# A change to a kernel

A Trainium2 kernel in raw Bass. Each change is traced through the code before it is run; then its result is given, and at the end why.

## The inputs

From the reference program:

~~~python
D_MODEL = 1024
BATCH = 1
SEQ = 256
DEPTH = 2
N_MIXERS = 2
PLE_DIM = 256
FFN_HIDDEN = ((8 * D_MODEL // 3 + 255) // 256) * 256
DA_HEADS = 8
DA_HEAD_DIM = D_MODEL // (2 * DA_HEADS)
Q_BLOCK = 128
NA_HEADS = 16
NA_HEAD_DIM = D_MODEL // NA_HEADS
GRID_W = 64
NA_KR = 8
NA_KC = 16
NORM_EPS = 1e-6
SUBLN_EPS = 1e-5
N_HEADS = 16
HEAD_DIM = D_MODEL // N_HEADS
HD = N_HEADS * HEAD_DIM
D_FF = ((8 * D_MODEL + 3 * 256 - 1) // (3 * 256)) * 256
BLOCK_Q = 128
N_A = DEPTH // 2
N_B = DEPTH - N_A
EPS = 1e-6
_drawn_inputs = setup_inputs
def setup_inputs(seed=0):
    out = dict(first_inputs(seed))
    for name, value in second_inputs(seed + 1).items():
        if name != "x":
            out[name + "_2"] = value
    return out
def setup_inputs(seed=0):
    import zlib
    import numpy as np
    out = dict(_drawn_inputs(seed))
    spreads = {}
    factors = {'norm_ple': 5.791,
     'da_lambda_k1': 8.0,
     'da_lambda_q2': 8.0,
     'na_b_qkv': 3.836,
     'attn_norm_g_2': 2.789,
     'shared_norm_g_2': 3.397,
     'shared_b_f_2': 5.372,
     'shared_k_norm_g_2': 8.0,
     'fox_q_norm_g_2': 8.0,
     'ple_norm_g_2': 8.0}
    for name, (base, spread) in spreads.items():
        noise = np.random.default_rng([zlib.crc32(name.encode()), seed]).standard_normal(out[name].shape)
        drawn = base * np.exp(spread * noise) if base else spread * noise
        out[name] = __import__('jax').numpy.asarray(drawn.astype(out[name].dtype))
    for name, factor in factors.items():
        out[name] = (out[name] * factor).astype(out[name].dtype)
    return out
~~~

## The kernel

This version passes the check below. Parts that the changes do not touch are left out, as marked.

~~~python
from contextlib import ExitStack
import math
import concourse.bass as bass
from concourse import mybir
F32 = mybir.dt.float32
F32R = mybir.dt.float32r
BF16 = mybir.dt.bfloat16
ALU = mybir.AluOpType
ACT = mybir.ActivationFunctionType
AX_X = mybir.AxisListType.X
P = 128
S = 256
T = S // P
D = 1024
KB = D // P
F = 2816
GC_COLS = 256
NG = F // GC_COLS
PD = 256
HG = 4
L_DA, L_NA, L_SB, L_FX = range(4)
LAYERS = 4
SCALE = 0.125
LAM_INIT = 0.8 - 0.6 * math.exp(-0.3 * 0)
MASKED = -1e30
EPS = 1e-6
SUB_EPS = 1e-5
RING = 6
AHEAD = RING - 1
U_QKV = 0
QK_UNITS, V_UNITS = KB // 2, KB // 4
GROUP_UNITS = QK_UNITS + V_UNITS
U_WO = U_QKV + HG * GROUP_UNITS
U_GU0 = U_WO + KB
U_FFN = U_GU0 + 4
U_PROJ_A = U_FFN + 6 * (NG - 1)
U_DOWN_LAST = U_PROJ_A + 1
U_PROJ_B = U_DOWN_LAST + 2
U_GATE = U_PROJ_B + 1
UNITS = U_GATE + KB
G_WO, G_DOWN, G_GATE, GROUPS = 4, 5, 6, 7
def count(labels):
    return {x: n + 1 for n, x in enumerate(labels)}
STEPS = [["evacqk"], ["turnqk"], ["scores0", "evacv"], ["scores1", "post0"], ["post1", "turnp0"],
         ["pv0", "turnp1"], ["pv1"], ["turno"]]
STEPS_FX = [["evacqk"], [], ["turnqk", "evacv"], ["scores0"], ["scores1", "post0"], ["turnp0", "post1"],
            ["pv0", "turnp1"], ["pv1"], ["turno"]]
def steps(L, s):
    table = STEPS_FX if L == L_FX else STEPS
    found = []
    for j in range(HG):
        r = s - GROUP_UNITS * j - QK_UNITS
        if 0 <= r < len(table):
            found += [(name, j) for name in table[r]]
    return found
def first_things(s):
    return s % GROUP_UNITS == QK_UNITS if s < U_WO else s in (U_WO, U_GU0)
def keys(L, t):
    return P if L >= L_SB and t == 0 else S
def p_blocks(L, t):
    n = keys(L, t) // P
    if L == L_DA:
        return [(0, b, k) for b in range(2) for k in range(n)]
    return [(q, b, k) for q in range(2) for b in range(2) for k in range(n)]
def turn_events():
    ev = []
    for L in range(LAYERS):
        for s in range(UNITS):
            if s == 0:
                ev += [("x", L, 0, q) for q in range(4)]
            if L == L_FX and s == 1:
                ev.append(("flog", L))
            if L == L_FX and s == 3:
                ev.append(("flogT", L))
            if L == L_FX and s == 4:
                ev.append(("fcum", L))
            for name, j in steps(L, s):
                if name == "turnqk":
                    ev += [("qk", L, j, t) for t in range(T)]
                elif name.startswith("turnp"):
                    t = int(name[-1])
                    ev += [("p", L, j, t, n) for n in range(len(p_blocks(L, t)) // 4)]
                elif name.startswith("pv"):
                    ev.append(("pv", L, j, int(name[-1])))
                elif name == "turno":
                    ev.append(("o", L, j))
            if s == U_GU0:
                ev += [("x", L, 1, q) for q in range(4)]
            if s == U_GU0 + 2:
                ev.append(("side", L))
            if U_FFN <= s < U_PROJ_A and (s - U_FFN) % 6 == 1:
# ... lines 92 to 94 left out
            if s == U_GATE:
                ev += [("x", L, 2, q) for q in range(4)]
    return ev
EV_LIST = turn_events()
EV = {x: n for n, x in enumerate(EV_LIST)}
SPLIT = count([x for x in EV_LIST if x[0] in ("x", "o", "g", "side")])
NORMS = [(L, n) for L in range(2) for n in range(3)] + [(1, 3)] + [(L, n) for L in range(2, 4) for n in range(3)]
NORM = count(NORMS)
ATT = count([(L, j, t) for L in range(LAYERS) for j in range(HG) for t in range(T)])
SOFT = count([(L, j, t) for L in (L_DA, L_NA, L_FX) for j in range(HG) for t in range(T)])
GAIN_MIX, GAIN_FFN, GAIN_PLE = [0, 8, 48, 56], [16, 24, 64, 72], [32, 40, 80, 88]
GAIN_SHARED, GAIN_SUB, GAIN_K, GAIN_Q, GAIN_ROWS = 96, 104, 105, 106, 107
def halves(q):
    return q // 2, q % 2
# ... lines 109 to 128 left out
def build(nc, a, out):
    ctx = ExitStack()
    with ctx:
        def sb(name, shape, dt=F32):
            return ctx.enter_context(nc.sbuf_tensor(name, shape, dt))
        def ps(name, shape):
            return ctx.enter_context(nc.psum_tensor(name, shape, F32))
        def sem(name):
            return ctx.enter_context(nc.semaphore(name))
# ... lines 138 to 191 left out
        rpb_dram = nc.dram_tensor("rpb_scratch", (120, 2, 31), F32, kind="Internal").ap()
        nfc_dram = nc.dram_tensor("nfc_scratch", (16, S), F32, kind="Internal").ap()
# ... lines 194 to 227 left out
        def acc_wait(eng, L, g, b, last):
            if g < HG:
                done, own = 2 * g + b // 2 + 1, b % 2 == 0
            else:
                done, own = 2 * HG + 3 * (g - HG) + b + 1, b < 3
            if own:
                eng.wait_ge(acc_done, (2 * HG + 3 * (GROUPS - HG)) * L + done)
            else:
                eng.wait_ge(unit_done, UNITS * L + last + 1)
        def wait_out(eng, e):
            eng.wait_ge(turn_out[e % 2], e // 2 + 1)
        def rs(L, n, t):
            i = NORM[(L, n)] - 1
            return rstd[:, i, t:t + 1]
# ... lines 242 to 244 left out
        def gate_up(L):
            if L < 2:
                return a["ffn_w_gate"][L], a["ffn_w_up"][L], 0
            return a["ffn_w_gu_2"][L - 2], a["ffn_w_gu_2"][L - 2], F
# ... lines 249 to 254 left out
        def _(sp):
            def load(u, parts, turns=0):
                if not isinstance(turns, int) or u >= RING:
                    sp.wait_ge(lo_done, turns * 6 + (u - RING + 1))
                for dst, src, n in parts:
                    sp.dma_start(dst, src).then_inc(weights_in[u % RING], 16 * n)
            def rows(w, kb, c0, c1):
                return w[kb * P:(kb + 1) * P, c0:c1]
            def gu_parts(L, u, b, c0):
                gate, up, at = gate_up(L)
                dst = raw[:, u % RING, :].rearrange("p (k s c) -> p s k c", k=2, s=2)
                parts = []
                for sx, (w, off) in enumerate(((gate, 0), (up, at))):
                    src = w[2 * b * P:(2 * b + 2) * P, bass.ds(c0 + off, GC_COLS)]
                    parts.append((dst[:, sx], src.rearrange("(k p) c -> p k c", p=P), 1))
                return parts
# ... lines 271 to 298 left out
                def proj_parts(u, half):
                    dst = raw[:, u % RING, :].rearrange("p (k c) -> p k c", k=2)
                    return [(dst, proj_w[L][:, half * 512:half * 512 + 512].rearrange("(k p) c -> p k c", p=P), 2)]
# ... lines 302 to 318 left out
        def _(pool):
            links = [0]
            def link(ins):
                links[0] += 1
                ins.then_inc(pool_link, 1)
                pool.wait_ge(pool_link, links[0])
# ... lines 325 to 361 left out
            def rms(dst, src, n, width, eps, ready):
                link(pool.tensor_scalar(dst, src, 1.0 / width, eps, ALU.mult, ALU.add))
                pool.tensor_tensor(dst, dst, powm[:, 0:n], ALU.pow).then_inc(ready, 1)
            def norm(L, n):
                i = NORM[(L, n)] - 1
                pool.wait_ge(ss_ready, 2 * (i + 1))
                rms(rstd[:, i, :], ss[:, i, :], 2, D, EPS, rstd_ready)
            def load_side(L):
                if L:
                    pool.wait_ge(turned, EV[("side", L - 1)] + 1)
                pool.dma_start(side[:, :, :], side_x[L].rearrange("(t p) c -> p t c", p=P)).then_inc(side_in, 16)
            def forget_bias(j):
                src = bias[:, 1, j, :].rearrange("p (x c) -> p x c", c=S)
                dst = bias[:, 0, j, :].rearrange("p (x c) -> p x c", c=S)
                m = incl[:, :].unsqueeze(1).to_broadcast([P, 4, P])
                pool.tensor_tensor(dst[:, :, 0:P], src[:, :, 0:P], m, ALU.add)
                pool.tensor_tensor(src[:, :, P:S], src[:, :, P:S], m, ALU.add).then_inc(bias_ready, 1)
            def load_nab(j):
                src = a["na_b_qkv"].rearrange("a (s c) -> a s c", s=3)[:, :, j * 256:j * 256 + 256]
                pool.dma_start(nab[:, j % 2, :].rearrange("p (s c) -> p s c", s=3),
                               src.to_broadcast([P, 3, 256])).then_inc(nab_in[j % 2], 16)
            for L in range(LAYERS):
                load_side(L)
                norm(L, 0)
                if L == L_FX:
                    pool.wait_ge(nfc_ready, 1)
                    pool.dma_start(nfc_dram[:, :], nfcT).then_inc(nfc_store, 16)
# ... lines 389 to 391 left out
                        .then_inc(nfc_load, 16)
                    pool.wait_ge(nfc_load, 16)
                    forget_bias(0)
                for s in range(U_GU0):
                    if L == L_NA and s < U_WO and s % GROUP_UNITS == 0:
                        j = s // GROUP_UNITS
                        if j >= 2:
                            pool.wait_ge(bank_out[3], GROUPS * L + j - 1)
                        load_nab(j)
                    for name, j in steps(L, s):
                        if L == L_FX and name == "evacqk":
                            for t in range(T):
                                pool.wait_ge(sh_ready, 2 * j + t + 1)
                                rms(r_h[:, t, :], ss_h[:, t, :], 8, 64, EPS, rh_ready)
                            if j + 1 < HG:
                                forget_bias(j + 1)
                        if L == L_DA and name.startswith("pv"):
                            t = int(name[-1])
                            pool.wait_ge(so_ready, 2 * j + t + 1)
                            rms(r_o[:, t, :], ss_o[:, t, :], 2, 128, SUB_EPS, ro_ready)
                norm(L, 1)
                if L == L_DA:
                    pool.wait_ge(rpb_store, 16)
                    pool.wait_ge(z_ready, ATT[(L_DA, HG - 1, T - 1)])
                    for t in range(T):
                        for r2 in range(2):
                            for j in range(HG):
                                for x in range(4):
                                    par, blk = x // 2, x % 2
# ... lines 421 to 436 left out
        def _(act):
            links = [0]
            def link(ins):
                links[0] += 1
                ins.then_inc(act_link, 1)
                act.wait_ge(act_link, links[0])
# ... lines 443 to 466 left out
            def split(u, parts, turns=0):
                act.wait_ge(weights_in[u % RING], turns * 32 + 32 * (u // RING + 1))
                if not isinstance(turns, int) or u >= RING:
                    act.wait_ge(unit_done, turns * 6 + (u - RING + 1))
                for c0, c1, g in parts:
                    scale = 1.0 if g is None else gain[:, g:g + 1]
                    ins = act.activation(whi[:, u % RING, c0:c1], raw[:, u % RING, c0:c1], ACT.Copy, scale=scale)
                ins.then_inc(hi_done, 1)
            def split_ahead(L, s):
                u = UNITS * L + s + AHEAD
                if u < LAYERS * UNITS:
                    split(u, unit_parts(u // UNITS, u % UNITS))
            def norm(L, n):
                i = NORM[(L, n)] - 1
                for t in range(T):
                    if 2 * i + t:
                        act.wait_ge(ss_ready, 2 * i + t)
                    act.activation(junk[:, :], h[:, t, :], ACT.Square, accum_out=ss[:, i, t:t + 1])\
                        .then_inc(ss_ready, 1)
            def turn_x(L, n):
                for q in range(4):
                    hf, t = halves(q)
                    e = EV[("x", L, n, q)]
                    act.wait_ge(turned, e + 1)
                    act.activation(xhi[:, 4 * hf:4 * hf + 4, t * P:(t + 1) * P],
                                   tb[e % 2][:, :].rearrange("p (k c) -> p k c", k=4), ACT.Copy).then_inc(turn_hi, 1)
                norm(L, n)
            def attention(L, name, j):
                t = int(name[-1]) if name[-1] in "01" else 0
                B = j % 2
                kk = keys(L, t)
                zt = z[:, t, :].rearrange("p (x c) -> p x c", c=S)[:, :, 0:kk]
                if name == "evacqk":
                    if L == L_NA:
                        return
                    act.wait_ge(rstd_ready, NORM[(L, 0)])
                    for t in range(T):
                        acc_wait(act, L, j, t, GROUP_UNITS * j + QK_UNITS - 1)
                        act.activation(qkv[:, B, t, 0:512], acc[t][:, :], ACT.Copy, scale=rs(L, 0, t))\
                            .then_inc(bank_out[t], 1)
                    if L == L_FX:
                        for t in range(T):
                            act.wait_ge(bank_out[t], GROUPS * L + j + 1)
                            act.activation(nab[:, t, 0:512], qkv[:, B, t, 0:512], ACT.Square).then_inc(sq_ready, 1)
                elif name == "turnqk":
                    for t in range(T):
                        e = EV[("qk", L, j, t)]
                        act.wait_ge(turned, e + 1)
                        src = tb[e % 2][:, :].rearrange("p (k c) -> p k c", k=4)
                        dst = qkT[:, :, t * P:(t + 1) * P]
                        if L == L_FX:
                            act.activation(dst[:, 0:2], src[:, 0:2], ACT.Copy, scale=gain[:, GAIN_Q:GAIN_Q + 1])
                            ins = act.activation(dst[:, 2:4], src[:, 2:4], ACT.Copy,
                                                 scale=gain[:, GAIN_K:GAIN_K + 1])
                        else:
                            ins = act.activation(dst, src, ACT.Copy)
                        ins.then_inc(turn_out[e % 2], 1)
                elif name.startswith("scores"):
                    if L == L_SB:
                        act.wait_ge(z_ready, ATT[(L, j, t)])
                        tmp = aT[:, t, :].rearrange("p (x c) -> p x c", c=S)[:, :, 0:kk]
                        act.activation(tmp, zt, ACT.Sigmoid, scale=-1.0)
                        act.activation(zt, zt, ACT.Sigmoid).then_inc(sp_ready, 1)
                    else:
                        if L == L_FX:
                            act.wait_ge(mx_ready, 2 * j + t + 1)
                        else:
# ... lines 534 to 537 left out
                        ins.then_inc(e_ready, 1)
                elif name.startswith("turnp"):
                    e = EV[("p", L, j, t, 0)]
                    act.wait_ge(turned, e + 1)
                    act.activation(aT[:, t, 0:512], tb[e % 2][:, :], ACT.Copy).then_inc(turn_out[e % 2], 1)
                elif name.startswith("pv"):
                    e = EV[("pv", L, j, t)]
                    if L == L_DA:
                        act.wait_ge(turned, e + 1)
                        for x in range(2):
                            ins = act.activation(aT[:, t, x * P:(x + 1) * P], tb[e % 2][:, x * P:(x + 1) * P], ACT.Square,
                                                 accum_out=ss_o[:, t, x:x + 1])
                        ins.then_inc(so_ready, 1)
                    if L == L_SB:
                        act.wait_ge(turned, e + 1)
                        act.activation(o[:, t, :], tb[e % 2][:, 0:256], ACT.Copy).then_inc(turn_out[e % 2], 1)
                elif name == "turno":
                    e = EV[("o", L, j)]
                    act.wait_ge(turned, e + 1)
                    act.activation(ohi[:, 2 * j:2 * j + 2, :], tb[e % 2][:, :].rearrange("p (k c) -> p k c", k=2),
                                   ACT.Copy).then_inc(turn_hi, 1)
            def hidden_sig(L, t, g):
                act.activation(aT[:, 0, t * 256:t * 256 + 256], sc[:, t, 0:256], ACT.Sigmoid, scale=rs(L, 1, t))\
                    .then_inc(sig_done, 1)
            act.wait_ge(gains_ready, 1)
            for u in range(AHEAD):
                split(u, unit_parts(0, u))
            for L in range(LAYERS):
                base = UNITS * L
                for s in range(U_FFN):
                    if s == 0:
                        turn_x(L, 0)
                    if s == U_GU0:
                        turn_x(L, 1)
                    if not first_things(s):
                        split_ahead(L, s)
                    for name, j in steps(L, s):
                        attention(L, name, j)
                    if L == L_DA and s == 0:
                        act.wait_ge(gains_ready, 2)
                    if L == L_DA and s == 2:
                        act.wait_ge(lam_dot, 2)
                        act.activation(lam[:, 2:4], lam[:, 0:2], ACT.Exp).then_inc(lam_exp, 1)
                    if L == L_SB and s == 2:
                        act.wait_ge(wf_g, 1)
                        act.activation(wfhi[:, :, :], wfg[:, :, :], ACT.Copy).then_inc(wf_hi, 1)
                    if L == L_FX and s == 2:
                        wait_out(act, EV[("flog", L)])
                        link(act.activation(f2[:, :, :], f[:, :, :], ACT.Abs))
                        link(act.activation(f2[:, :, :], f2[:, :, :], ACT.Exp, scale=-1.0))
                        act.activation(f2[:, :, :], f2[:, :, :], ACT.Ln, bias=1.0).then_inc(f_sp, 1)
                    if s == U_GU0 + 2:
                        e = EV[("side", L)]
                        act.wait_ge(turned, e + 1)
                        act.activation(phi[:, :, :], tb[e % 2][:, :].rearrange("p (k c) -> p k c", k=2), ACT.Copy)\
                            .then_inc(turn_hi, 1)
                    if first_things(s):
                        split_ahead(L, s)
                g0 = 13 * L
                act.wait_ge(rstd_ready, NORM[(L, 1)])
                act.wait_ge(gu_done, g0 + 1)
                hidden_sig(L, 0, 0)
                act.wait_ge(unit_done, base + U_GU0 + 4)
                hidden_sig(L, 1, 0)
                def ffn_body(i, peeled):
                    for b in range(6):
                        if b == 1:
                            for t in range(T):
                                e = EV[("g", L, 0, t)]
                                act.wait_ge(turned, i * 2 + (e + 1))
                                act.activation(ghi[:, :, t * P:(t + 1) * P],
                                               tb[e % 2][:, 0:256].rearrange("p (k c) -> p k c", k=2),
                                               ACT.Copy).then_inc(turn_hi, 1)
                        if b == 4:
                            act.wait_ge(gu_done, i + (g0 + 2))
                            hidden_sig(L, 0, i)
                            act.wait_ge(unit_done, i * 6 + (base + U_FFN + 4))
                            hidden_sig(L, 1, i)
                        if peeled:
                            split_ahead(L, U_FFN + 6 * i + b)
                        else:
                            u = base + U_FFN + b + AHEAD
                            split(u, unit_parts(L, U_FFN + b + AHEAD), i)
                with act.Fori(0, NG - 2) as i:
# ... lines 622 to 654 left out
        def _(dve):
            links = [0]
            def link(ins):
                links[0] += 1
                ins.then_inc(dve_link, 1)
                dve.wait_ge(dve_link, links[0])
            def split(u, parts, turns=0):
                dve.wait_ge(hi_done, turns * 6 + (u + 1))
                for c0, c1, g in parts:
                    w, hi, lo = (x[:, u % RING, c0:c1] for x in (raw, whi, wlo))
                    if g is None:
                        ins = dve.tensor_tensor(lo, w, hi.bitcast(F32), ALU.subtract)
                    else:
                        ins = dve.scalar_tensor_tensor(out=lo, in0=w, scalar=gain[:, g:g + 1],
                                                       in1=hi.bitcast(F32), op0=ALU.mult, op1=ALU.subtract)
                ins.then_inc(lo_done, 1)
            def split_ahead(L, s):
                u = UNITS * L + s + AHEAD
                if u < LAYERS * UNITS:
                    split(u, unit_parts(u // UNITS, u % UNITS))
            def lo_half(label, lo, hi, src, e, turns=0, per=0):
                dve.wait_ge(turn_hi, turns * per + SPLIT[label])
                dve.tensor_tensor(lo, src, hi.bitcast(F32), ALU.subtract).then_inc(turn_out[e % 2], 1)
            def turn_x(L, n):
                for q in range(4):
                    hf, t = halves(q)
                    e = EV[("x", L, n, q)]
                    at = (slice(None), slice(4 * hf, 4 * hf + 4), slice(t * P, (t + 1) * P))
                    lo_half(("x", L, n, q), xlo[at], xhi[at],
                            tb[e % 2][:, :].rearrange("p (k c) -> p k c", k=4), e)
            def add_to_h(L, g, last):
                for q in range(4):
                    hf, t = halves(q)
                    acc_wait(dve, L, g, q, last)
                    hq = h[:, t, hf * 512:hf * 512 + 512]
                    dve.tensor_tensor(hq, acc[q][:, :], hq, ALU.add).then_inc(bank_out[q], 1)
            def scores(L, j, t):
                kk = keys(L, t)
                zt = z[:, t, :].rearrange("p (x c) -> p x c", c=S)[:, :, 0:kk]
# ... lines 694 to 696 left out
                elif L in (L_NA, L_SB):
                    dve.wait_ge(bias_ready, HG + T)
                elif L == L_FX:
                    dve.wait_ge(bias_ready, HG + T + j + 1)
                dve.wait_ge(scores_done, ATT[(L, j, t)])
                if L == L_SB:
# ... lines 703 to 743 left out
            def attention(L, name, j):
                t = int(name[-1]) if name[-1] in "01" else 0
                B = j % 2
                if name in ("evacqk", "evacv"):
                    dve.wait_ge(rstd_ready, NORM[(L, 0)])
                    half, c0, c1 = (0, 0, 512) if name == "evacqk" else (1, 512, 768)
                    if L == L_NA:
                        dve.wait_ge(nab_in[B], 16 * (j // 2 + 1))
                        for t in range(T):
                            b = 2 * half + t
                            acc_wait(dve, L, j, b, GROUP_UNITS * j + (GROUP_UNITS if half else QK_UNITS) - 1)
                            dve.scalar_tensor_tensor(out=qkv[:, B, t, c0:c1], in0=acc[b][:, 0:c1 - c0],
                                                     scalar=rs(L, 0, t), in1=nab[:, B, c0:c1], op0=ALU.mult,
                                                     op1=ALU.add).then_inc(bank_out[b], 1)
                    elif half:
                        for t in range(T):
                            acc_wait(dve, L, j, 2 + t, GROUP_UNITS * (j + 1) - 1)
                            dve.tensor_scalar(qkv[:, B, t, c0:c1], acc[2 + t][:, 0:256], rs(L, 0, t), None,
                                              ALU.mult).then_inc(bank_out[2 + t], 1)
                    if L == L_FX and not half:
                        for t in range(T):
                            dve.wait_ge(sq_ready, 2 * j + t + 1)
                            dve.tensor_reduce(ss_h[:, t, :], nab[:, t, 0:512].rearrange("p (x c) -> p x c", c=64),
                                              AX_X, ALU.add).then_inc(sh_ready, 1)
                elif name == "turnqk" and L == L_FX:
                        for t in range(T):
                            dve.wait_ge(rh_ready, 2 * j + t + 1)
                            x = qkv[:, B, t, 0:512].rearrange("p (x c) -> p x c", c=64)
                            dve.tensor_tensor(x, x, r_h[:, t, :].unsqueeze(2).to_broadcast([P, 8, 64]), ALU.mult)\
                                .then_inc(qk_ready, 1)
                elif name == "scores0":
                    scores(L, j, 0)
                elif name == "scores1":
                    scores(L, j, 1)
                elif name.startswith("post"):
                    after_exp(L, j, t)
                elif name.startswith("turnp"):
                    if ("p", L, j, t, 1) in EV:
                        e = EV[("p", L, j, t, 1)]
                        dve.wait_ge(turned, e + 1)
                        dve.tensor_copy(aT[:, t, 512:1024], tb[e % 2][:, :]).then_inc(turn_out[e % 2], 1)
                elif name.startswith("pv"):
                    e = EV[("pv", L, j, t)]
                    src = tb[e % 2]
                    if L == L_DA:
                        dve.wait_ge(ro_ready, 2 * j + t + 1)
                        dve.tensor_tensor(o[:, t, :].rearrange("p (x c) -> p x c", x=2),
# ... lines 791 to 804 left out
            def hidden(L, wait_base, turns=0, per=0):
                for t in range(T):
                    sg = aT[:, 0, t * 256:t * 256 + 256]
                    dve.wait_ge(sig_done, turns * per + (wait_base + t + 1))
                    dve.scalar_tensor_tensor(out=sg, in0=sc[:, t, 256:512], scalar=rs(L, 1, t), in1=sg,
                                             op0=ALU.mult, op1=ALU.mult).then_inc(gmid, 1)
                for t in range(T):
                    sg = aT[:, 0, t * 256:t * 256 + 256]
                    dve.wait_ge(gmid, turns * per + (wait_base + t + 1))
                    dve.scalar_tensor_tensor(out=aT[:, 1, t * 256:t * 256 + 256], in0=sc[:, t, 0:256],
                                             scalar=rs(L, 1, t), in1=sg, op0=ALU.mult, op1=ALU.mult)\
                        .then_inc(gu_out, 1)
# ... lines 817 to 826 left out
            dve.wait_ge(gains_ready, 2)
            for u in range(1, AHEAD):
                split(u, unit_parts(0, u))
            for L in range(LAYERS):
                base = UNITS * L
                for s in range(U_FFN):
                    if s == 0:
                        turn_x(L, 0)
                    if s == U_GU0:
                        add_to_h(L, G_WO, U_GU0 - 1)
                        turn_x(L, 1)
                    if not first_things(s):
                        split_ahead(L, s)
                    for name, j in steps(L, s):
                        attention(L, name, j)
                    if L == L_DA and s == 1:
                        dve.wait_ge(misc_in, 16 * 7)
                        for i in range(2):
                            dve.tensor_tensor_reduce(out=lam_in[:, 2 * i, :], in0=lam_in[:, 2 * i, :],
                                                     in1=lam_in[:, 2 * i + 1, :], scale=1.0, scalar=0.0,
                                                     op0=ALU.mult, op1=ALU.add, accum_out=lam[:, i:i + 1])\
                                .then_inc(lam_dot, 1)
                    if L == L_DA and s == 3:
                        dve.wait_ge(lam_exp, 1)
                        link(dve.tensor_tensor(lam[:, 0:1], lam[:, 3:4], lam[:, 2:3], ALU.subtract))
                        link(dve.tensor_scalar(lam[:, 1:2], lam[:, 0:1], -LAM_INIT, None, ALU.add))
                    if L == L_SB and s == 1:
                        dst = wfg[:, :, :].rearrange("p k (j q b) -> p q (k j) b", q=2, b=2)
                        src = wf[:, :, :].rearrange("p k (j b q) -> p q (k j) b", q=2, b=2)
# ... lines 856 to 860 left out
                        ins.then_inc(wf_g, 1)
                    if L == L_SB and s == 3:
                        dve.wait_ge(wf_hi, 1)
                        dve.tensor_tensor(wflo[:, :, :], wfg[:, :, :], wfhi[:, :, :].bitcast(F32), ALU.subtract)\
                            .then_inc(wf_ready, 1)
                    if L == L_FX and s == 1:
# ... lines 867 to 876 left out
                        ins.then_inc(turn_out[e % 2], 1)
                    if L == L_FX and s == 2:
                        dve.wait_ge(f_sp, 1)
                        link(dve.tensor_scalar(f[:, :, :], f[:, :, :], 0.0, 1.0 / SCALE, ALU.min, ALU.mult))
                        dve.scalar_tensor_tensor(out=f2[:, :, :], in0=f2[:, :, :], scalar=1.0 / SCALE,
                                                 in1=f[:, :, :], op0=ALU.mult, op1=ALU.subtract).then_inc(f_ready, 1)
                    if L == L_FX and s == 3:
                        e = EV[("flogT", L)]
                        dve.wait_ge(turned, e + 1)
# ... lines 886 to 888 left out
                        dve.tensor_tensor_scan(nfcT, ones_sb[0:16, 0:1].to_broadcast([16, S]), fT, 0.0, ALU.mult, ALU.add)\
                            .then_inc(nfc_ready, 1)
                    if L == L_FX and s == 4:
                        e = EV[("fcum", L)]
                        dve.wait_ge(turned, e + 1)
                        ins = dve.tensor_scalar(nfc[:, :, :], tb[e % 2][:, 0:32].rearrange("p (t c) -> p t c", t=T),
                                                SCALE, None, ALU.mult)
                        ins.then_inc(turn_out[e % 2], 1)
                        wait_out(dve, e)
                    if s == U_GU0 + 2:
                        e = EV[("side", L)]
                        lo_half(("side", L), plo[:, :, :], phi[:, :, :],
                                tb[e % 2][:, :].rearrange("p (k c) -> p k c", k=2), e)
                    if first_things(s):
                        split_ahead(L, s)
                dve.wait_ge(rstd_ready, NORM[(L, 1)])
                hidden(L, 2 * NG * L)
                def ffn_body(i, peeled):
                    for b in range(6):
                        if b == 1:
                            for t in range(T):
                                e = EV[("g", L, 0, t)]
                                at = (slice(None), slice(None), slice(t * P, (t + 1) * P))
                                lo_half(("g", L, 0, t), glo[at], ghi[at],
                                        tb[e % 2][:, 0:256].rearrange("p (k c) -> p k c", k=2), e, i, 2)
                        if b == 4:
                            hidden(L, 2 * NG * L + 2, i, 2)
                        if peeled:
                            split_ahead(L, U_FFN + 6 * i + b)
                        else:
                            split(base + U_FFN + b + AHEAD, unit_parts(L, U_FFN + b + AHEAD), i)
                with dve.Fori(0, NG - 2) as i:
                    ffn_body(i, False)
                ffn_body(NG - 2, True)
                for s in range(U_PROJ_A, UNITS):
                    if s == U_PROJ_A:
                        for t in range(T):
                            e = EV[("g", L, NG - 1, t)]
                            at = (slice(None), slice(None), slice(t * P, (t + 1) * P))
                            lo_half(("g", L, NG - 1, t), glo[at], ghi[at],
                                    tb[e % 2][:, 0:256].rearrange("p (k c) -> p k c", k=2), e)
# ... lines 930 to 956 left out
        def _(pe):
            def use(e, turns=0):
                if e >= 2:
                    pe.wait_ge(turn_out[e % 2], turns + e // 2)
            def ready(u, turns=0):
                pe.wait_ge(lo_done, turns * 6 + (u + 1))
            def three(dst, xh, xl, wh, wl, first, last):
                pe.matmul(dst, xh, wh, start=first, stop=False)
                pe.matmul(dst, xh, wl, start=False, stop=False)
                return pe.matmul(dst, xl, wh, start=False, stop=last)
# ... lines 967 to 996 left out
            def gu_unit(L, s, b, turns=0):
                u = UNITS * L + s
                ready(u, turns)
                for t in range(T):
                    if b == 0:
                        if s == U_GU0:
                            pe.wait_ge(z_ready, ATT[(L, HG - 1, T - 1)])
                        else:
                            pe.wait_ge(gu_out, turns * 2 + (2 * NG * L + t + 1))
# ... lines 1006 to 1028 left out
            def turn(e, blocks, width=P):
                for n, src in enumerate(blocks):
                    rows, cols = src.shape[0], src.shape[1]
                    ins = pe.transpose(tb[e % 2][0:cols, n * rows:(n + 1) * rows], src, ident[0:rows, 0:rows])
                ins.then_inc(turned, 1)
            def turn_x(L, n, h_ready):
                for q in range(4):
                    hf, t = halves(q)
                    e = EV[("x", L, n, q)]
                    use(e)
                    h_ready(q)
                    turn(e, [h[:, t, (4 * hf + k) * P:(4 * hf + k + 1) * P] for k in range(4)])
            def attention(L, name, j):
                t = int(name[-1]) if name[-1] in "01" else 0
                B = j % 2
                if name == "turnqk":
                    for t in range(T):
                        e = EV[("qk", L, j, t)]
                        use(e)
                        if L == L_FX:
                            pe.wait_ge(qk_ready, 2 * j + t + 1)
                        else:
                            pe.wait_ge(bank_out[t], GROUPS * L + j + 1)
                        turn(e, [qkv[:, B, t, k * P:(k + 1) * P] for k in range(4)])
                elif name.startswith("scores"):
                    for tt in range(T):
                        wait_out(pe, EV[("qk", L, j, tt)])
                    n = ATT[(L, j, t)] - 1
                    if n:
                        pe.wait_ge(z_ready, n)
                    if L and j == 0 and t == 0:
                        pe.wait_ge(proj_out, 4 * L)
                    kk = keys(L, t)
                    for q in range(2):
                        for b in range(2):
                            ins = pe.matmul(sc[:, q, b * S:b * S + kk], qkT[64 * q:64 * q + 64, b, t * P:(t + 1) * P],
                                            qkT[64 * q:64 * q + 64, 2 + b, 0:kk], start=True, stop=True)
                    ins.then_inc(scores_done, 1)
                elif name.startswith("turnp"):
                    if L == L_DA:
                        pe.wait_ge(a_ready, 2 * j + t + 1)
                    elif L == L_SB:
                        pe.wait_ge(arg_ready, 2 * j + t + 1)
                    else:
                        pe.wait_ge(e_ready, SOFT[(L, j, t)])
                    blocks = p_blocks(L, t)
                    for n in range(len(blocks) // 4):
                        e = EV[("p", L, j, t, n)]
                        use(e)
                        turn(e, [z[:, t, q * 512 + b * 256 + k * P:q * 512 + b * 256 + (k + 1) * P]
                                 for q, b, k in blocks[4 * n:4 * n + 4]])
                elif name.startswith("pv"):
                    e = EV[("pv", L, j, t)]
                    use(e)
                    blocks = p_blocks(L, t)
                    for n in range(len(blocks) // 4):
                        wait_out(pe, EV[("p", L, j, t, n)])
                    nk = keys(L, t) // P
                    for kt in range(nk):
                        pe.wait_ge(bank_out[2 + kt], GROUPS * L + j + 1)
                    for n, (q, b, k) in enumerate(blocks):
                        w = P if L == L_DA else 64
                        c = b * P + (0 if L == L_DA else 64 * q)
                        ins = pe.matmul(tb[e % 2][:, c:c + w], aT[:, t, n * P:(n + 1) * P],
                                        qkv[:, B, k, 512 + c:512 + c + w], start=(k == 0), stop=(k == nk - 1))
                    ins.then_inc(turned, 1)
                elif name == "turno":
                    e = EV[("o", L, j)]
                    use(e)
                    for t in range(T):
                        wait_out(pe, EV[("pv", L, j, t)])
                    turn(e, [o[:, t, k * P:(k + 1) * P] for k in range(2) for t in range(T)])
            def turn_g(L, g, wait, turns=0):
                for t in range(T):
                    e = EV[("g", L, g, t)]
                    use(e, turns)
                    pe.wait_ge(gu_out, turns * 2 + (wait + t + 1))
                    turn(e, [aT[:, 1, t * 256 + k * P:t * 256 + (k + 1) * P] for k in range(2)])
            def down_unit(L, s, b, g, first, last, turns=0):
                if b == 0:
                    for t in range(T):
                        e = EV[("g", L, g, t)]
                        pe.wait_ge(turn_out[e % 2], turns + (e // 2 + 1))
                wide_unit(L, s, b, ghi, glo, first, last, G_DOWN, [(0, 512), (512, 1024)], turns)
# ... lines 1113 to 1119 left out
            for L in range(LAYERS):
                def h_start(q):
                    if L == 0:
                        pe.wait_ge(x_in, 32)
                    elif L == 2:
                        pe.wait_ge(fin_ready, q + 1)
                    else:
                        pe.wait_ge(bank_out[q], GROUPS * L)
                for s in range(U_FFN):
                    if s == 0:
                        turn_x(L, 0, h_start)
                    if s == U_GU0:
                        turn_x(L, 1, lambda q: pe.wait_ge(bank_out[q], GROUPS * L + G_WO + 1))
                    if L == L_FX and s == 1:
                        e = EV[("flog", L)]
                        use(e)
# ... lines 1136 to 1143 left out
                        ins.then_inc(turned, 1)
                    if L == L_FX and s == 3:
                        e = EV[("flogT", L)]
                        use(e)
                        pe.wait_ge(f_ready, 1)
                        turn(e, [f2[:, t, :] for t in range(T)])
                    if L == L_FX and s == 4:
                        e = EV[("fcum", L)]
                        use(e)
                        pe.wait_ge(nfc_ready, 1)
                        turn(e, [nfcT[:, t * P:(t + 1) * P] for t in range(T)])
                    for name, j in steps(L, s):
                        attention(L, name, j)
                    if s == U_GU0 + 2:
                        e = EV[("side", L)]
                        use(e)
                        pe.wait_ge(side_in, 16 * (L + 1))
                        turn(e, [side[:, t, k * P:(k + 1) * P] for k in range(2) for t in range(T)])
                    if s < U_WO:
                        if s in (0, 2):
                            for q in range(2):
                                wait_out(pe, EV[("x", L, 0, q + s)])
                        qkv_unit(L, s)
                    elif s < U_GU0:
                        kb = s - U_WO
                        wait_out(pe, EV[("o", L, kb // 2)])
                        wide_unit(L, s, kb, ohi, olo, kb == 0, kb == KB - 1, G_WO, [(0, 512), (512, 1024)])
                    else:
                        if s in (U_GU0, U_GU0 + 2):
                            for q in range(2):
                                wait_out(pe, EV[("x", L, 1, q + (2 if s > U_GU0 else 0))])
                        gu_unit(L, s, s - U_GU0)
                def ffn_body(i, first):
                    for b in range(4):
                        if b == 1:
                            turn_g(L, 0, 2 * NG * L, i)
                        gu_unit(L, U_FFN + b, b, i)
                    for b in range(2):
                        down_unit(L, U_FFN + 4 + b, b, 0, first and b == 0, False, i)
# ... lines 1183 to 1196 left out
_INS = ['x', 'p', 'norm_mix', 'norm_ffn', 'norm_ple', 'norm_final', 'da_w_qkv', 'da_w_o', 'da_lambda_q1',
# ... lines 1198 to 1202 left out
def kernel(**inputs):
# ... lines 1204 to 1209 left out
    for name in _INS:
        x = _np.ascontiguousarray(inputs[name])
        arrays[f"in_{name}"] = x
        args[name] = nc.dram_tensor(f"in_{name}", x.shape, _mybir.dt.from_np(x.dtype), kind="ExternalInput").ap()
    out = nc.dram_tensor("out", (1, S, D), _mybir.dt.float32, kind="ExternalOutput").ap()
# ... lines 1215 to 1218 left out
~~~

## The check

Each version is built for the chip and then run in the instruction-level simulator with its race detector on. The run must end, and the outputs must be finite and agree with the reference within bounds. A version can fail by a data race, a semaphore race, a deadlock, NaN or inf, wrong values, a read of memory that it has not written, or a refusal by the build. The simulator fills memory that was never written with NaN and refuses most reads of bytes that still belong to an earlier tile. The race detector takes semaphore waits and drains, with what follows from them, as order. Queue order serves between TensorE's matmuls and transposes, except in the row-tile case below; on another engine it does not order a compute instruction's write after an earlier compute instruction's read, whatever the distance. It also counts as data races, when nothing orders them, two engines on one PSUM bank and 32-partition quadrant, reads included; two matmuls from different row tiles of one tiling mode into one bank and quadrant; and two Pool instructions in which different Q7 cores both read or both write the same 16 partitions, the cores being counted from each operand's start partition. A wait on an engine's compute instruction covers its earlier compute instructions. Most reads of SBUF or PSUM bytes last written under another tensor's name are refused, padding included.

## Change 1, to the kernel above

~~~diff
--- before.py
+++ after.py
@@ -26,7 +26,7 @@
 EPS = 1e-6
 SUB_EPS = 1e-5
 RING = 6
-AHEAD = RING - 1
+AHEAD = RING - 2
 U_QKV = 0
 QK_UNITS, V_UNITS = KB // 2, KB // 4
 GROUP_UNITS = QK_UNITS + V_UNITS
@@ -41,20 +41,43 @@
 G_WO, G_DOWN, G_GATE, GROUPS = 4, 5, 6, 7
 def count(labels):
     return {x: n + 1 for n, x in enumerate(labels)}
-STEPS = [["evacqk"], ["turnqk"], ["scores0", "evacv"], ["scores1", "post0"], ["post1", "turnp0"],
-         ["pv0", "turnp1"], ["pv1"], ["turno"]]
-STEPS_FX = [["evacqk"], [], ["turnqk", "evacv"], ["scores0"], ["scores1", "post0"], ["turnp0", "post1"],
-            ["pv0", "turnp1"], ["pv1"], ["turno"]]
-def steps(L, s):
-    table = STEPS_FX if L == L_FX else STEPS
+PE_STEPS = {
+    L_DA: [["evacqk"], ["turnqk"], ["scores0"], ["scores1"], [], ["turnp0"], ["pv0", "turnp1"], ["pv1"], ["turno"]],
+    L_NA: [["evacqk"], ["turnqk"], ["scores0"], ["scores1"], ["turnp0"], ["pv0", "turnp1"], ["pv1"], ["turno"]],
+    L_SB: [["evacqk"], ["turnqk"], ["scores0"], ["scores1"], [], ["turnp0"], ["pv0", "turnp1"], ["pv1"], ["turno"]],
+    L_FX: [["evacqk"], [], ["turnqk"], ["scores0"], ["scores1"], ["turnp0"], ["pv0", "turnp1"], ["pv1"], ["turno"]],
+}
+ACT_STEPS = {
+    L_DA: [["evacqk"], ["turnqk"], [], ["exp0"], ["exp1"], ["turnp0"], ["|", "pv0", "turnp1"], ["pv1"], ["turno"]],
+    L_NA: [["evacqk"], ["turnqk"], [], ["exp0"], ["turnp0", "exp1"], ["|", "turnp1"], [], ["turno"]],
+    L_SB: [["evacqk"], ["turnqk"], [], ["exp0"], ["exp1"], ["turnp0"], ["|", "pv0", "turnp1"], ["pv1"], ["turno"]],
+    L_FX: [["evacqk"], [], ["turnqk"], [], ["exp0"], ["turnp0", "exp1"], ["|", "turnp1"], [], ["turno"]],
+}
+DVE_STEPS = {
+    L_DA: [["|"], ["|"], ["scores0"], ["scores1", "evacv"], ["post0"], ["post1"], ["|", "turnp1", "pv0"], ["|", "pv1"],
+           ["turno"]],
+    L_NA: [["evacqk"], ["|"], ["scores0"], ["scores1", "evacv"], ["turnp0", "post0"],
+           ["pv0", "|", "turnp1", "post1"], ["pv1"], ["turno"]],
+    L_SB: [["|"], ["|"], ["scores0"], ["scores1", "evacv"], ["post0"], ["post1", "turnp0"], ["|", "turnp1", "pv0"],
+           ["pv1"], ["turno"]],
+    L_FX: [["evacqk"], ["headnorm"], ["|"], ["scores0", "evacv"], ["scores1"], ["turnp0", "post0"],
+           ["pv0", "|", "turnp1", "post1"], ["pv1"], ["turno"]],
+}
+def steps(tables, L, s):
     found = []
     for j in range(HG):
         r = s - GROUP_UNITS * j - QK_UNITS
-        if 0 <= r < len(table):
-            found += [(name, j) for name in table[r]]
+        if 0 <= r < len(tables[L]):
+            found += [(name, j) for name in tables[L][r]]
     return found
-def first_things(s):
-    return s % GROUP_UNITS == QK_UNITS if s < U_WO else s in (U_WO, U_GU0)
+def around_split(tables, L, s):
+    before, after = [], []
+    for j in range(HG):
+        names = [x for x, g in steps(tables, L, s) if g == j]
+        at = names.index("|") if "|" in names else len(names)
+        before += [(x, j) for x in names[:at]]
+        after += [(x, j) for x in names[at + 1:]]
+    return before, after
 def keys(L, t):
     return P if L >= L_SB and t == 0 else S
 def p_blocks(L, t):
@@ -74,7 +97,7 @@
                 ev.append(("flogT", L))
             if L == L_FX and s == 4:
                 ev.append(("fcum", L))
-            for name, j in steps(L, s):
+            for name, j in steps(PE_STEPS, L, s):
                 if name == "turnqk":
                     ev += [("qk", L, j, t) for t in range(T)]
                 elif name.startswith("turnp"):
@@ -398,7 +421,7 @@
                         if j >= 2:
                             pool.wait_ge(bank_out[3], GROUPS * L + j - 1)
                         load_nab(j)
-                    for name, j in steps(L, s):
+                    for name, j in steps(PE_STEPS, L, s):
                         if L == L_FX and name == "evacqk":
                             for t in range(T):
                                 pool.wait_ge(sh_ready, 2 * j + t + 1)
@@ -521,7 +544,7 @@
                         else:
                             ins = act.activation(dst, src, ACT.Copy)
                         ins.then_inc(turn_out[e % 2], 1)
-                elif name.startswith("scores"):
+                elif name.startswith("exp"):
                     if L == L_SB:
                         act.wait_ge(z_ready, ATT[(L, j, t)])
                         tmp = aT[:, t, :].rearrange("p (x c) -> p x c", c=S)[:, :, 0:kk]
@@ -569,9 +592,11 @@
                         turn_x(L, 0)
                     if s == U_GU0:
                         turn_x(L, 1)
-                    if not first_things(s):
-                        split_ahead(L, s)
-                    for name, j in steps(L, s):
+                    before, after = around_split(ACT_STEPS, L, s)
+                    for name, j in before:
+                        attention(L, name, j)
+                    split_ahead(L, s)
+                    for name, j in after:
                         attention(L, name, j)
                     if L == L_DA and s == 0:
                         act.wait_ge(gains_ready, 2)
@@ -591,8 +616,6 @@
                         act.wait_ge(turned, e + 1)
                         act.activation(phi[:, :, :], tb[e % 2][:, :].rearrange("p (k c) -> p k c", k=2), ACT.Copy)\
                             .then_inc(turn_hi, 1)
-                    if first_things(s):
-                        split_ahead(L, s)
                 g0 = 13 * L
                 act.wait_ge(rstd_ready, NORM[(L, 1)])
                 act.wait_ge(gu_done, g0 + 1)
@@ -765,7 +788,7 @@
                             dve.wait_ge(sq_ready, 2 * j + t + 1)
                             dve.tensor_reduce(ss_h[:, t, :], nab[:, t, 0:512].rearrange("p (x c) -> p x c", c=64),
                                               AX_X, ALU.add).then_inc(sh_ready, 1)
-                elif name == "turnqk" and L == L_FX:
+                elif name == "headnorm":
                         for t in range(T):
                             dve.wait_ge(rh_ready, 2 * j + t + 1)
                             x = qkv[:, B, t, 0:512].rearrange("p (x c) -> p x c", c=64)
@@ -835,9 +858,11 @@
                     if s == U_GU0:
                         add_to_h(L, G_WO, U_GU0 - 1)
                         turn_x(L, 1)
-                    if not first_things(s):
-                        split_ahead(L, s)
-                    for name, j in steps(L, s):
+                    before, after = around_split(DVE_STEPS, L, s)
+                    for name, j in before:
+                        attention(L, name, j)
+                    split_ahead(L, s)
+                    for name, j in after:
                         attention(L, name, j)
                     if L == L_DA and s == 1:
                         dve.wait_ge(misc_in, 16 * 7)
@@ -899,8 +924,6 @@
                         e = EV[("side", L)]
                         lo_half(("side", L), plo[:, :, :], phi[:, :, :],
                                 tb[e % 2][:, :].rearrange("p (k c) -> p k c", k=2), e)
-                    if first_things(s):
-                        split_ahead(L, s)
                 dve.wait_ge(rstd_ready, NORM[(L, 1)])
                 hidden(L, 2 * NG * L)
                 def ffn_body(i, peeled):
@@ -1152,7 +1175,7 @@
                         use(e)
                         pe.wait_ge(nfc_ready, 1)
                         turn(e, [nfcT[:, t * P:(t + 1) * P] for t in range(T)])
-                    for name, j in steps(L, s):
+                    for name, j in steps(PE_STEPS, L, s):
                         attention(L, name, j)
                     if s == U_GU0 + 2:
                         e = EV[("side", L)]
~~~

### Trace

1. The diff, hunk by hunk.
 - `AHEAD` goes from 5 to 4. It touches the prologue splits, `split_ahead`, the loop body of `ffn_body`, and the counts `hi_done` and `lo_done`.
 - One `STEPS`/`STEPS_FX` pair becomes `PE_STEPS`, `ACT_STEPS` and `DVE_STEPS`. `first_things` goes and `around_split` comes, dividing each group's items at "|".
 - `turn_events` takes `PE_STEPS`, so event numbers, the `tb` parity and `turn_out` are renumbered.
 - Pool uses `PE_STEPS`.
 - ACT's "scores" branch is renamed "exp". ACT's step loop now runs before, split, after, and the late split is removed.
 - DVE's "turnqk" for `L_FX` becomes "headnorm". The DVE loop changes likewise and its late split goes.
 - PE takes `PE_STEPS`.

2. Constants: `GROUP_UNITS` = 6, `QK_UNITS` = 4, `U_WO` = 24, `U_GU0` = 32, `U_FFN` = 36, `U_PROJ_A` = 96, `UNITS` = 108. For group j, r = s − 6j − 4. Tables have 8 or 9 rows, so rows 6, 7 and 8 of j fall on rows 0, 1 and 2 of j+1. The last item is at s = 22 + 8 = 30, below 32.

3. Does `AHEAD` = 4 break the weight ring? The prologue splits units 0..3 and step s splits u = s + 4. ACT waits `unit_done >= u - RING + 1` = s − 1, so unit s − 2 must be finished, which is looser than before. The sync queue's load wait depends on u only. In the loop, u = base + 36 + b + 4 + 6i; with i up to 8 and b up to 5 the largest in-layer unit is 93, below 96. The six-unit period keeps the slot fixed as six units pass per trip. `unit_parts` is partly left out and is not judged. The ring counts hold.

4. Names: does every table entry reach a branch? ACT "exp0" matches `name.startswith("exp")`. DVE "headnorm" is matched exactly. "|" is dropped by `names[at + 1:]` and never reaches `attention`. Pool still finds "evacqk" and "pv" in `PE_STEPS`. No operand changes, so legality is unaffected.

5. Order within one step. `around_split` collects all groups' "before" items, then the split, then all "after" items. For `L_DA`:
 - ACT row 7 is `["pv1"]`, row 1 is `["turnqk"]`; neither has "|", so both precede the split.
 - DVE row 7 is `["|", "pv1"]`, so `pv1` follows the split. DVE row 1 is `["|"]`.
 - PE at that step runs `pv1` of j, then `turnqk` of j+1.
 Question: can ACT finish `turnqk` before its split when DVE frees the `tb` bank only after its own split?

6. Event numbers in layer 0. x: 0..3. Group 0: qk 4 and 5 at s = 5; p0 = 6 at s = 9 (DA has four blocks, one event); pv0 = 7 and p1 = 8 at s = 10; pv1 = 9 at s = 11. Group 1's qk are 10 and 11, also at s = 11. The left-out lines of `turn_events` come after the FFN condition and add no events here.

7. Earlier trips first.
 - s = 5: ACT's `turnqk` of group 0 waits for events 4 and 5; these use x events 2 and 3, freed at s = 0 by DVE's `turn_x`, which precedes its split. It closes.
 - s = 9: p0 = 6 needs event 4 out, from ACT at s = 5. It closes if DVE's `post0`, in row 4 at s = 8, feeds `a_ready`; `after_exp` is partly left out.
 - s = 10: ACT does `evacqk` of group 1, waiting on unit 9, which PE completes without step 10. Then it splits u = 14, then `pv0`, `turnp1`. DVE splits u = 14, whose `hi_done` ACT gives before its `pv0`, and then does `pv0`. PE's p1 = 8 needs event 6 out. No circle here.

8. s = 11.
 - PE: `pv1` (9) has `use(9)`, needing event 7 out, which DVE gives at s = 10. It turns. Then qk 10: `use(10)` waits `turn_out[0] >= 5`, the even events 0, 2, 4, 6, 8; event 8 is freed by ACT's `turnp1` at s = 10. It turns. Then qk 11: `use(11)` waits `turn_out[1] >= 5`, the odd events 1, 3, 5, 7, 9. Event 9 is `pv1`.
 - Who frees event 9? ACT's DA `pv` branch ends with `ins.then_inc(so_ready, 1)` and raises no `turn_out`. Pool only answers with `ro_ready`. The reader left is DVE's `pv`, which waits `dve.wait_ge(ro_ready, 2 * j + t + 1)` and writes `o`. Its tail is left out, but no other printed `pv` consumer for DA can raise that count.
 - DVE: the "before" list is empty, so it goes to `split_ahead(0, 11)`, u = 15, and waits `hi_done >= 16`.
 - ACT: `hi_done` stands at 4 from the prologue plus 11 from steps 0..10, which is 15. The sixteenth comes from ACT's own split at s = 11. Before it ACT does `pv1`, then `turnqk` of group 1: t = 0 waits `turned >= 11` (met), t = 1 waits `turned >= 12`, which is event 11.

9. The circle: ACT waits for PE's event 11; PE waits for event 9 to be freed by DVE's `pv1`; DVE waits for `hi_done` 16; ACT raises that only after `turnqk`. Could a spare `hi_done` exist? Each `split` increments once, and u + 1 is the exact running total, so no. Could another increment reach `turn_out[1]` = 5? Event 11 is not turned, and later odd events come after it, so no. In the earlier code s = 11 had 11 % 6 = 5, not `QK_UNITS`, so both engines split before attention and no circle formed. It is closed by counts alone, on any schedule.

10. Remaining places, briefly.
 - NA row 7 of j and row 1 of j+1: DVE has `["turno"]` before and ACT has `turno`, `turnqk` before, so the bank is freed without the split.
 - FX row 6: DVE `pv0` and `evacqk` precede the split, and ACT's `evacqk` precedes its own. It closes.
 - SB: ACT itself frees `pv`, so the same overlap does not bind DVE.
 - `evacv`, a row later in DA, NA and SB, still ends before row 6 rewrites `acc[2]` and `acc[3]`.

11. Weighing: the circle in the differential-attention layer at s = 11, group 0 against group 1, is certain and comes early. No data race was found before it in the printed lines. The run is expected to stop with ACT, PE and DVE waiting on one another.

Verdict before the run: it deadlocks (chance of passing: 4 in 100).

### Result

The version deadlocked.

~~~text
DeadlockException: Deadlock detected!
simulate(): machine quiescent with 22 timeline(s) still parked — deadlock:
  core 0 I-104: parked on SemWait { wait: SyncWait { sync_type: semaphore, id: 107, ant_name: Some("lo_done"), wait_mode: sem_ge_imm, wait_value: Some(16), wait_reg: None }, receive_overhead_ns: 0 }
  core 0 I-1247: parked on SemWait { wait: SyncWait { sync_type: semaphore, id: 121, ant_name: Some("turned"), wait_mode: sem_ge_imm, wait_value: Some(12), wait_reg: None }, receive_overhead_ns: 8 }
  core 0 I-3118: parked on SemWait { wait: SyncWait { sync_type: semaphore, id: 106, ant_name: Some("hi_done"), wait_mode: sem_ge_imm, wait_value: Some(16), wait_reg: None }, receive_overhead_ns: 7 }
  core 0 I-5222: parked on SemWait { wait: SyncWait { sync_type: semaphore, id: 124, ant_name: Some("turn_out1"), wait_mode: sem_ge_imm, wait_value: Some(5), wait_reg: None }, receive_overhead_ns: 12 }
  core 0 I-913: parked on SemWait { wait: SyncWait { sync_type: semaphore, id: 145, ant_name: Some("so_ready"), wait_mode: sem_ge_imm, wait_value: Some(3), wait_reg: None }, receive_overhead_ns: 35 }
[cut]
~~~

## Trying a fix

Steps 8 and 9 found it: ACT waits `turned` 12, PE waits `turn_out1` 5, and DVE waits `hi_done` 16, while `so_ready` 3 and `lo_done` 16 wait behind them. ACT's split must precede its differential-attention `turnqk`, while `pv1` stays before the split.

~~~diff
--- before.py
+++ after.py
@@ -49,5 +49,5 @@
 }
 ACT_STEPS = {
-    L_DA: [["evacqk"], ["turnqk"], [], ["exp0"], ["exp1"], ["turnp0"], ["|", "pv0", "turnp1"], ["pv1"], ["turno"]],
+    L_DA: [["evacqk"], ["|", "turnqk"], [], ["exp0"], ["exp1"], ["turnp0"], ["|", "pv0", "turnp1"], ["pv1"], ["turno"]],
     L_NA: [["evacqk"], ["turnqk"], [], ["exp0"], ["turnp0", "exp1"], ["|", "turnp1"], [], ["turno"]],
     L_SB: [["evacqk"], ["turnqk"], [], ["exp0"], ["exp1"], ["turnp0"], ["|", "pv0", "turnp1"], ["pv1"], ["turno"]],
~~~

At s = 11 ACT runs `pv1`, then its split, which needs only PE's step 9. DVE can then split, run `pv1` and free event 9, so PE turns event 11 and ACT's `turnqk` ends. Groups 2 and 3 follow the same rows. No count changes. The printed rows of the other layers close as well; the remaining risk lies in left-out waits of `after_exp`, `scores` and the steps after `U_PROJ_A` with `AHEAD` = 4. Chance of passing: 85 in 100.

The patched version deadlocked.

~~~text
DeadlockException: Deadlock detected!
simulate(): machine quiescent with 39 timeline(s) still parked — deadlock:
  core 0 I-10554: parked on DeviceAcquire { device: Engine { engine: DVE, component: WAIT_STAGE }, role: OTHER, parts: DeviceParts { mask: 65535, mode: 0 } }
  core 0 I-10555: parked on DeviceAcquire { device: Engine { engine: DVE, component: WAIT_STAGE }, role: OTHER, parts: DeviceParts { mask: 65535, mode: 0 } }
  core 0 I-10556: parked on DeviceAcquire { device: Engine { engine: DVE, component: WAIT_STAGE }, role: OTHER, parts: DeviceParts { mask: 65535, mode: 0 } }
  core 0 I-10557: parked on DeviceAcquire { device: Engine { engine: DVE, component: WAIT_STAGE }, role: OTHER, parts: DeviceParts { mask: 65535, mode: 0 } }
[cut]
~~~

### A second try, on top of the first

The first circle, as recounted, is closed by the first try; another one that it hid now most likely shows. The message, cut, shows only DVE instructions I-10554 to I-10557 queued behind a parked one, and names no semaphore. The change moved `evacv` from row 2 (row 2 in `STEPS_FX` too) to row 3, behind a `scores` item. For group 3 row 3 is s = 25. PE's unit 24, the first of `G_WO`, overwrites all four `acc` banks, so likely waits for `bank_out[2]` and `bank_out[3]`, which `evacv` raises. DVE waits first for `scores_done`, given by PE's `scores1` (`scores0` in `L_FX`) at s = 25, after unit 24. A repair can empty the banks before that wait. Putting `evacv` first in row 3 of all four DVE tables does so and keeps its step.

~~~diff
--- before.py
+++ after.py
@@ -55,11 +55,11 @@
 }
 DVE_STEPS = {
-    L_DA: [["|"], ["|"], ["scores0"], ["scores1", "evacv"], ["post0"], ["post1"], ["|", "turnp1", "pv0"], ["|", "pv1"],
+    L_DA: [["|"], ["|"], ["scores0"], ["evacv", "scores1"], ["post0"], ["post1"], ["|", "turnp1", "pv0"], ["|", "pv1"],
            ["turno"]],
-    L_NA: [["evacqk"], ["|"], ["scores0"], ["scores1", "evacv"], ["turnp0", "post0"],
+    L_NA: [["evacqk"], ["|"], ["scores0"], ["evacv", "scores1"], ["turnp0", "post0"],
            ["pv0", "|", "turnp1", "post1"], ["pv1"], ["turno"]],
-    L_SB: [["|"], ["|"], ["scores0"], ["scores1", "evacv"], ["post0"], ["post1", "turnp0"], ["|", "turnp1", "pv0"],
+    L_SB: [["|"], ["|"], ["scores0"], ["evacv", "scores1"], ["post0"], ["post1", "turnp0"], ["|", "turnp1", "pv0"],
            ["pv1"], ["turno"]],
-    L_FX: [["evacqk"], ["headnorm"], ["|"], ["scores0", "evacv"], ["scores1"], ["turnp0", "post0"],
+    L_FX: [["evacqk"], ["headnorm"], ["|"], ["evacv", "scores0"], ["scores1"], ["turnp0", "post0"],
            ["pv0", "|", "turnp1", "post1"], ["pv1"], ["turno"]],
 }
~~~

At s = 25 `evacv` of group 3 waits only for unit 23. DVE reaches it after `scores0` or `turno` of s = 24, which PE serves before unit 24, and after a split whose ACT side needs unit 22. So the banks are freed and PE goes on to s = 25. No count changes, and `qkv` columns 512 to 768 are written by nothing else. A wait or a shared buffer in the left-out lines of `after_exp` or `scores` could still hold a further fault. Chance of passing: 83 in 100.

The patched version passed the check.

The pass confirms both orders together; neither the four swaps singly nor a chip was tried. The two patches together cure both faults and keep `AHEAD` = 4. That `wide_unit` waits for the banks was a guess at left-out lines. "must precede" is too strong: DVE's `pv1` before its split would also serve. "needs only PE's step 9" omits `weights_in`; "waits only for unit 23" omits `rstd_ready` and, in `L_NA`, `nab_in`.

## Why change 1 failed

Two circles had to be opened, and one rule, from the code, decides both: each queue meets its waits in order, so a wait must not stand before the work that another queue needs in order to satisfy it.

For the weight split, `first_things` protected the old kernel. It was false at s = 11, so ACT and DVE both split before their attention work.

For the accumulators, group 3 is the special case: its V banks are taken over by `G_WO` at s = 24, not by another group. The old tables put `evacv` at s = 24, behind nothing that PE issues after that unit: `scores0` of group 3 (`turnqk` in `L_FX`) comes earlier in the same step. Row 3 put it behind scores matmuls that PE issues a step later. With `evacv` first, all that it needs from PE comes before unit 24.

A chip would hang too; the Trainium skill's page on debugging hangs names an unsatisfiable set of semaphore waits as a usual cause.

The trace in hindsight. Steps 8 and 9 of the trace hold and decide the first deadlock.

Step 10 is false where it says that `evacv` "still ends before row 6 rewrites `acc[2]` and `acc[3]`". That compares group with group, but after group 3 comes no row 6 of a next group: s = 24 already starts `wide_unit` for `G_WO`, whose banks `add_to_h` reads as `acc[0..3]`. The run after the first try deadlocked, and the patched version, which differs from it only in the place of `evacv`, passed. So the place of `evacv` was the second fault. That PE's wait for those banks lies in `wide_unit` or the lines beside it stays likely, since they are partly left out.

The first try's forecast repeated the slip with "The printed rows of the other layers close as well": it had followed the splits and `tb`, not the last use of `acc`.

The tail of DVE's `pv` was left out too; the first result settled that doubt.

To carry over. When work is moved around a split that two queues share, check for every overlap of groups that what one queue waits for before its split is not released by the other only after it. Check the last group separately, where the next phase takes over the accumulator banks earlier than another group would.
